# A change to a kernel

A Trainium2 kernel in raw Bass. Each change is traced through the code before it is run; then its result is given, and at the end why.

## The inputs

From the reference program:

~~~python
D_MODEL = 1024
BATCH = 1
SEQ = 256
DEPTH = 1
DEC_BATCH = 8
DEC_SEQ = 4
PAST_LEN = 2048
PAGE_SIZE = 128
A_HEADS = 8
A_HEAD_DIM = 64
A_WIDTH = A_HEADS * A_HEAD_DIM
DILATED = ((128, 1), (512, 4), (2048, 16))
WIN_MAX = max(w for w, _ in DILATED)
QB = 128
POOL_WINDOWS = (2, 4, 8, 16)
POOL_GROUPS = len(POOL_WINDOWS)
B_WIDTH = D_MODEL - A_WIDTH
POOL_GROUP_DIM = B_WIDTH // POOL_GROUPS
POOL_STATE = max(POOL_WINDOWS) - 1
MIX_IN = 3 * A_WIDTH + B_WIDTH
MIX_OUT = A_WIDTH + B_WIDTH
N_MEM = 256
X_HEADS = 4
X_HEAD_DIM = D_MODEL // X_HEADS
X_WIDTH = X_HEADS * X_HEAD_DIM
N_EXPERTS = 32
TOP_K = 4
D_FF = D_MODEL
SWIGLU_LIMIT = 7.0
SWIGLU_ALPHA = 1.702
MOE_BLOCK = 128
N_BUCKETS = 32
REL_MAX_DIST = WIN_MAX
RMS_EPS = 1e-6
NEG = -1e30
kernel_name = 'hybrid_dilated_pool_moe_decode_step'
_drawn_inputs = setup_inputs
def setup_inputs(seed: int = 0) -> dict:
    key = jax.random.key(seed)
    ks = iter(jax.random.split(key, 32))
    def nrm(shape, scale=1.0):
        return jax.random.normal(next(ks), shape, jnp.float32) * scale
    def gain(shape):
        return 1.0 + nrm(shape, 0.05)
    lb = min(WIN_MAX, PAST_LEN)
    return {
        'x_prompt': nrm((BATCH, SEQ, D_MODEL)),
        'x_sample': nrm((DEC_BATCH, DEC_SEQ, D_MODEL)),
        'cache_k_win': nrm((DEPTH, DEC_BATCH, lb, A_HEADS, A_HEAD_DIM)),
        'cache_v_win': nrm((DEPTH, DEC_BATCH, lb, A_HEADS, A_HEAD_DIM)),
        'state_pool': nrm((DEPTH, DEC_BATCH, POOL_STATE, B_WIDTH)),
        'cache_mem_k': nrm((DEPTH, DEC_BATCH, N_MEM, X_HEADS, X_HEAD_DIM)),
        'cache_mem_v': nrm((DEPTH, DEC_BATCH, N_MEM, X_HEADS, X_HEAD_DIM)),
        'mem_prompt': nrm((BATCH, N_MEM, D_MODEL)),
        'rel_bias': nrm((N_BUCKETS, A_HEADS), 0.5),
        'g_mix': gain((DEPTH, D_MODEL)),
        'w_in': nrm((DEPTH, D_MODEL, MIX_IN), D_MODEL ** -0.5),
        'w_pool': nrm((DEPTH, POOL_GROUPS, POOL_GROUP_DIM, POOL_GROUP_DIM), POOL_GROUP_DIM ** -0.5),
        'pool_scale': gain((DEPTH, B_WIDTH)),
        'w_out': nrm((DEPTH, MIX_OUT, D_MODEL), MIX_OUT ** -0.5),
        'g_mem': gain((DEPTH, D_MODEL)),
        'g_x': gain((DEPTH, D_MODEL)),
        'w_xq': nrm((DEPTH, D_MODEL, X_WIDTH), D_MODEL ** -0.5),
        'w_xk': nrm((DEPTH, D_MODEL, X_WIDTH), D_MODEL ** -0.5),
        'w_xv': nrm((DEPTH, D_MODEL, X_WIDTH), D_MODEL ** -0.5),
        'w_xo': nrm((DEPTH, X_WIDTH, D_MODEL), X_WIDTH ** -0.5),
        'g_ff': gain((DEPTH, D_MODEL)),
        'w_router': nrm((DEPTH, D_MODEL, N_EXPERTS), D_MODEL ** -0.5),
        'b_router': nrm((DEPTH, N_EXPERTS), 0.01),
        'w_gate_up': nrm((DEPTH, N_EXPERTS, D_MODEL, 2 * D_FF), D_MODEL ** -0.5),
        'b_gate_up': nrm((DEPTH, N_EXPERTS, 2 * D_FF), 0.01),
        'w_down': nrm((DEPTH, N_EXPERTS, D_FF, D_MODEL), D_FF ** -0.5),
        'b_down': nrm((DEPTH, N_EXPERTS, D_MODEL), 0.01),
        'g_final': gain((D_MODEL,)),
    }
def setup_inputs(seed=0):
    import zlib
    import numpy as np
    out = dict(_drawn_inputs(seed))
    spreads = {}
    factors = {'g_x': 3.142, 'b_gate_up': 8.0, 'b_down': 8.0}
    for name, (base, spread) in spreads.items():
        noise = np.random.default_rng([zlib.crc32(name.encode()), seed]).standard_normal(out[name].shape)
        drawn = base * np.exp(spread * noise) if base else spread * noise
        out[name] = __import__('jax').numpy.asarray(drawn.astype(out[name].dtype))
    for name, factor in factors.items():
        out[name] = (out[name] * factor).astype(out[name].dtype)
    return out
~~~

## The kernel

This version passes the check below. Parts that the changes do not touch are left out, as marked.

~~~python
import math
from contextlib import ExitStack
import concourse.bass as bass
import numpy as np
from concourse import mybir
P = 128
D = 1024
KC = D // P
SEQ, DEC_B, DEC_T = 256, 8, 4
NS = DEC_B * DEC_T
T = SEQ + NS
TOK = [(0, P), (P, P), (SEQ, NS)]
PAST = 2048
HEADS, HD = 8, 64
AW = HEADS * HD
NMEM, XH, XHD = 256, 4, 256
POOLW = (2, 4, 8, 16)
STATE = max(POOLW) - 1
EXPERTS, TOPK = 32, 4
CAP = 64
ROUNDS = -(-T // CAP)
STEPS = EXPERTS * ROUNDS
LOT = 4
NTAB = STEPS + 4
FAR = float(2 ** 20)
NEG = -1e30
EPS = 1e-6
BUCKETS = 32
TOEP = 384
def buckets(dist):
    half = BUCKETS // 2
    n = np.maximum(dist, 1).astype(np.float32)
    large = half + (np.log(n / np.float32(half)) / np.float32(math.log(PAST / half))
                    * np.float32(BUCKETS - half)).astype(np.int32)
    return np.where(dist < half, dist, np.minimum(large, BUCKETS - 1))
def bias_rows(dist, add):
    d = np.asarray(dist)
    out = np.zeros((BUCKETS + 1, d.size), np.float32)
    out[buckets(np.clip(d, 0, PAST)), np.arange(d.size)] = 1.0
    out[BUCKETS] = add
    return out
def constants():
# ... lines 43 to 65 left out
    return {
# ... lines 67 to 70 left out
        "c_first": np.tile(first.reshape(1, 64), (P, 1)).astype(np.float32),
        "c_ident": np.eye(P, dtype=np.float32),
        "c_before": (p[:, None] < p[None, :]).astype(np.float32),
        "c_iota": np.tile(np.arange(CAP, dtype=np.float32), (P, 2)),
        "c_expert": (np.arange(96)[:, None] % 32 == n[None, :] % 32).astype(np.float32),
    }
def build(nc, i, o):
    f32, bf16, u32, i32 = mybir.dt.float32, mybir.dt.bfloat16, mybir.dt.uint32, mybir.dt.int32
    ALU, ACT, AX = mybir.AluOpType, mybir.ActivationFunctionType, mybir.AxisListType
    ds = bass.ds
    ctx = ExitStack()
    with ctx:
        def sb(name, shape, dt=f32):
            return ctx.enter_context(nc.sbuf_tensor(name, shape, dt))
        def sem(name):
            return ctx.enter_context(nc.semaphore(name))
        toep_dram = nc.dram_tensor("toep_dram", (P, HEADS, TOEP), f32, kind="Internal").ap()
# ... lines 88 to 94 left out
        mv = sb("mv", [P, 2, D])
# ... lines 96 to 118 left out
        UP = STATE + SEQ
# ... lines 120 to 123 left out
        US = STATE + DEC_T
# ... lines 125 to 130 left out
        before = mkTf[:, 256:384]
# ... lines 132 to 140 left out
        S_ = [small[:, 128 * s:128 * s + 96].rearrange("p (k t h) -> p k t h", k=3, t=DEC_T) for s in range(2)]
# ... lines 142 to 198 left out
        MROWS = [P, P, 3 * NS]
        TURN = 7
        bank = [ctx.enter_context(nc.psum_tensor(f"bank{b}", [P, 512], f32)) for b in range(8)]
        sx_bank = bank[7]
        jobs = []
        def add(*name):
            jobs.append(name)
        add("bias_w"), add("bias_f")
        for t in range(3):
# ... lines 208 to 217 left out
        for t in range(3):
            add("trq", t), add("trk", t)
        add("fresh", 0), add("fresh", 1)
        add("state"), add("utp"), add("uts")
        for g in range(4):
            add("pool", g)
        COPIES = [7, 2, 1, 1, 1, 1, 1, 1, 2, 5, 2, 2, 6]
        ROUND_AT = {3: 1, 7: 2}
        UNITS = [(hp, qt) for hp in range(4) for qt in range(2)]
        add("s", 0, 0), add("s", 0, 1)
        FILL = {(b, lot): [] for b in range(DEC_B) for lot in range(2)}
        for t in range(2):
            for h in range(2):
                FILL[0, t].append(("trm", t, h))
        for n, (t, h) in enumerate([(0, 0), (0, 1), (1, 0), (1, 1)]):
            FILL[1 + n // 2, n % 2].append(("mk", t, h))
            FILL[3, n // 2].append(("trmk", t, h))
            FILL[3 + n, 1].append(("mv", t, h))
        add("qb", 0, 0), add("qb", 0, 1)
        for b in range(DEC_B):
# ... lines 238 to 263 left out
        XUNITS = [(hp, qt) for hp in range(2) for qt in range(2)]
# ... lines 265 to 285 left out
        def place(name):
            n = number[name]
            return n % TURN, n // TURN
        def take(pe, *name):
            b, use = place(name)
            if use:
                pe.wait_ge(bank_free[b], use)
            return bank[b], bank_full[b]
        def product(eng, *name):
            b, use = place(name)
            eng.wait_ge(bank_full[b], use + 1)
            return bank[b], bank_free[b]
        def read_out(eng, *name):
            b, use = place(name)
            eng.wait_ge(bank_free[b], use + 1)
        loaded = {}
        def load(eng, name, out, in_):
            eng.dma_start(out, in_).then_inc(loaded[name], 16)
# ... lines 304 to 308 left out
        wide_in = [sem(f"wide_in{k}") for k in range(KC)]
# ... lines 310 to 342 left out
        qparts_in = sem("qparts_in")
        toph = sem("toph")
        hots = sem("hots")
        gexp = sem("gexp")
        gmats = sem("gmats")
        most_in = sem("most_in")
        stored = {n: sem(f"stored_{n}") for n in ("copies", "kv", "pool", "mk", "mv", "y")}
        dve_done = sem("dve_done")
        act_done = sem("act_done")
        pool_done = sem("pool_done")
        onehot_in, pick_in, xe_in, xg_full, gc_in, uc_in, gu_in, sg_in, a_in, at_full, at_in, y_read = (
            sem(n) for n in ("onehot_in", "pick_in", "xe_in", "xg_full", "gc_in", "uc_in", "gu_in", "sg_in", "a_in", "at_full",
                             "at_in", "y_read"))
# ... lines 356 to 363 left out
        ROUTED = (0, 2, 1)
        BACK = [(0, 0), (2, None), (0, 1), (1, 0), (1, 1)]
        LAST = (2, 0, 1)
        KEEP = PAST - DEC_T
        pieces = []
        for b in range(DEC_B):
            for src, dst in (("cache_k_win", "k_win_sample"), ("cache_v_win", "v_win_sample")):
                for h in range(2):
                    pieces.append(tuple(ap.rearrange("s h d -> (s h d)").rearrange("(c a n) -> c a n", c=2, a=P)[h]
                                        for ap in (o[dst][0, b, 0:KEEP], i[src][0, b, DEC_T:PAST])))
        w_in = i["w_in"][0].rearrange("(k p) n -> k p n", p=P)
        def wch(name):
            return i[name][0].rearrange("(k p) n -> k p n", p=P)
        SLIM = ["w_xk", "w_xv", "w_out", "w_xq", "w_xo"]
        LEAVES = [0, 4, 1, 5, 2, 6, 3, 7]
        SLIM_LAST = [("mk", 1, 1), ("mv", 1, 1), ("out", 2), ("xq", 7), None]
        block = ctx.enter_context(nc.Block())
        @block.sync
        def _(sp):
            load(sp, "ident", ident[:, :], i["c_ident"])
            for t, (t0, n) in enumerate(TOK):
                src = i["x_prompt"][0, t0:t0 + n, :] if t < 2 else i["x_sample"].rearrange("b t d -> (b t) d")
                load(sp, f"x{t}", x[0:n, t, :], src)
            load(sp, "rel", rb[0:BUCKETS, :], i["rel_bias"])
            load(sp, "cbias", cb[:, 0:TOEP + 6 * P + 4 * NS], i["c_bias"])
            load(sp, "cfresh", fmask[:, :], i["c_fresh"])
            load(sp, "gcol", gcol[:, :, :], i["g_all"])
            for k in range(KC):
                sp.dma_start(wide[:, k, :], w_in[k]).then_inc(wide_in[k], 16)
            load(sp, "cfirst", bs, i["c_first"])
            load(sp, "state", state, i["state_pool"][0].rearrange("b s d -> (b s) d"))
            load(sp, "wpool", wpool, i["w_pool"][0].rearrange("g c e -> c g e"))
            load(sp, "pscale", pscale[:, :], i["pool_scale_col"])
            load(sp, "iota", iota[:, :], i["c_iota"])
            def copy(n):
                for _ in range(n):
                    dst, src = pieces.pop(0)
                    sp.dma_start(dst, src).then_inc(stored["copies"], 16)
            def slim_round(r):
                if r and r != 3:
                    b, use = place(SLIM_LAST[r - 1])
                    sp.wait_ge(bank_full[b], use + 1)
                src = wch(SLIM[r])
                for n, k in enumerate(LEAVES if r == 3 else range(KC)):
                    if r == 3:
                        sp.wait_ge(out_used, n // 2 + 1)
                    sp.dma_start(slim[:, k, :], src[k]).then_inc(slim_in[k], 16)
            slim_round(0)
            b, use = place(("tr1", 2, 1))
            sp.wait_ge(bank_full[b], use + 1)
            load(sp, "mem", hn[:, 0:2, :], i["mem_prompt"][0].rearrange("(t p) d -> p t d", p=P))
            copy(3)
            sp.wait_ge(toep_out, 32)
            skew = bass.AP(toep_dram.tensor, P - 1, [[HEADS * TOEP - 1, P], [TOEP, HEADS], [1, SEQ]])
            load(sp, "toep", bias, skew)
            copy(COPIES.pop(0) - 3)
            sp.wait_ge(stored["pool"], 48)
            load(sp, "diag", own, i["c_diag"])
            def window(dst, cache, b, s):
                src = cache[0, b]
                sp.dma_start(dst[:, 0:4, :], src[PAST - 512:PAST].rearrange("(p t) h d -> p t (h d)", p=P)).then_inc(s, 16)
                sp.dma_start(dst[:, 4:8, :], src.rearrange("(p t) h d -> p t (h d)", p=P)[:, 0:4, :]).then_inc(s, 16)
            b, use = place(("u", 3))
            sp.wait_ge(bank_full[b], use + 1)
            window(kwin[0], i["cache_k_win"], 0, k_in[0])
            window(vwin, i["cache_v_win"], 0, v_in)
            window(kwin[1], i["cache_k_win"], 1, k_in[1])
            copy(COPIES.pop(0))
            for b in range(1, DEC_B):
                if b + 1 < DEC_B:
                    sp.wait_ge(scored, b)
                    window(kwin[(b + 1) % 2], i["cache_k_win"], b + 1, k_in[(b + 1) % 2])
                if b in ROUND_AT:
                    slim_round(ROUND_AT[b])
                else:
                    copy(COPIES.pop(0))
                bb, use = place(("pv", b - 1))
                sp.wait_ge(bank_full[bb], use + 1)
                window(vwin, i["cache_v_win"], b, v_in)
            copy(COPIES.pop(0))
            sp.wait_ge(scored, DEC_B)
            def cache_mem(dst, name, b, s):
                sp.dma_start(dst, i[name][0, b].rearrange("(m p) h d -> p m (h d)", p=P)).then_inc(s, 16)
            for b in range(4):
                cache_mem(cmem[b], "cache_mem_k", b, ck_in[b])
            copy(COPIES.pop(0))
            slim_round(3)
            bb, use = place(("pvt", DEC_B - 1))
            sp.wait_ge(bank_full[bb], use + 1)
            for b in range(4):
                cache_mem(cmem[4 + b], "cache_mem_v", b, cv_in[b])
            for s in range(3):
                load(sp, f"braw{s}", braw[32 * s:32 * s + 32, :], i["b_gate_up"][0])
            for b in range(4, DEC_B):
                bb, use = place(("trck", b - 4, 1, 1))
                sp.wait_ge(bank_full[bb], use + 1)
                cache_mem(cmem[b - 4], "cache_mem_k", b, ck_in[b - 4])
                if b == 5:
                    copy(COPIES.pop(0))
            for b in range(4, DEC_B):
                bb, use = place(("trck", b, 1, 1))
                sp.wait_ge(bank_full[bb], use + 1)
                cache_mem(cmem[b - 4], "cache_mem_v", b, cv_in[b])
            slim_round(4)
            copy(COPIES.pop(0))
            read_out(sp, "xpt", 3)
            b, use = place(("xo_", 3))
            sp.wait_ge(bank_full[b], use + 1)
            load(sp, "xdiag", xown, i["c_xdiag"])
            load(sp, "before", before, i["c_before"])
            load(sp, "wr", wr, i["w_router"][0].rearrange("(p k) n -> p k n", k=KC))
            copy(COPIES.pop(0))
            b, use = place(("pvxt", 1))
            sp.wait_ge(bank_full[b], use + 1)
            load(sp, "bdn", bdn, i["b_down"][0])
            load(sp, "brow", brow, i["b_router"])
            load(sp, "expert", expert1, i["c_expert"])
            sp.wait_ge(stored["mv"], 16)
            load(sp, "gfin", gfin, i["g_final_rows"])
            def gate_up(e, c):
                rows = i["w_gate_up"][0, e].rearrange("e d n -> (e d) n") if not isinstance(e, int) else i["w_gate_up"][0, e]
                return rows.rearrange("(p k) n -> p k n", k=KC)[:, 2 * c:2 * c + 2, :]
            def down(e, h):
                rows = i["w_down"][0, e].rearrange("e d n -> (e d) n") if not isinstance(e, int) else i["w_down"][0, e]
                return rows[512 * h:512 * h + 512, :].rearrange("(p j) n -> p j n", j=4)
            def step0():
                sp.wait_ge(wide_used, 8)
                for c in range(4):
                    sp.dma_start(wide[:, 2 * c:2 * c + 2, :], gate_up(0, c)).then_inc(wide_in[2 * c], 16)
                copy(COPIES.pop(0))
                for h in range(2):
                    sp.wait_ge(slim_used, 4 * h + 4)
                    sp.dma_start(slim[:, 4 * h:4 * h + 4, :], down(0, h)).then_inc(slim_in[4 * h], 16)
            def step(e, n):
                for c in range(4):
                    sp.wait_ge(wide_used, 8 * n + 2 * c + 2)
                    sp.dma_start(wide[:, 2 * c:2 * c + 2, :], gate_up(ds(e, 1), c)).then_inc(wide_in[2 * c], 16)
                for h in range(2):
                    sp.wait_ge(slim_used, 8 * n + 4 * h + 4)
                    sp.dma_start(slim[:, 4 * h:4 * h + 4, :], down(ds(e, 1), h)).then_inc(slim_in[4 * h], 16)
            step0()
            copy(len(pieces))
            with sp.Fori(1, EXPERTS) as e:
                step(e, e)
            sp.wait_ge(most_in, 1)
            crowd = sp.value_load(most[0:1, 0:1], min_val=0, max_val=T)
            with sp.If(crowd > CAP):
                with sp.Fori(1, ROUNDS) as j:
                    with sp.Fori(0, EXPERTS) as e:
                        step(e, j * EXPERTS + e)
            for c, t in enumerate(LAST):
                n = TOK[t][1]
                sp.wait_ge(fin, c + 1)
                dst = o["y_prompt"][0, TOK[t][0]:TOK[t][0] + n, :] if t < 2 else o["y_sample"].rearrange("b t d -> (b t) d")
                sp.dma_start(dst, xout[t][0:n, :]).then_inc(stored["y"], 16)
            sp.wait_ge(stored["y"], 48)
            sp.wait_ge(stored["copies"], 16 * 4 * DEC_B)
        @block.gpsimd
        def _(pool):
            step = [0]
            def link(ins):
                step[0] += 1
                ins.then_inc(pool_done, 1)
                pool.wait_ge(pool_done, step[0])
            nc.gpsimd.memset(ones[:, :], 1.0).then_inc(consts, 1)
            pool.dma_start(o["pool_sample"][0, :, 0:STATE - DEC_T, :], i["state_pool"][0, :, DEC_T:STATE, :]).then_inc(stored["pool"], 16)
            gff_rows = i["g_all"][:, 3, :].rearrange("(b k) a -> a b k", k=KC)
            for a in range(KC):
                pool.dma_start(gff[16 * a:16 * a + 16, :], gff_rows[a], allow_slow_non_contiguous=True).then_inc(gff_in, 16)
            for h in range(HEADS):
                read_out(pool, "toep", h)
            pool.dma_start(toep_dram[:, 0:5, :], toep_sb[0]).then_inc(toep_out, 16)
            pool.dma_start(toep_dram[:, 5:8, :], toep_sb[1]).then_inc(toep_out, 16)
            for c, (kp, ks) in ((1, ("k_win_prompt", "k_win_sample")), (2, ("v_win_prompt", "v_win_sample"))):
                read_out(pool, "qkv", 0, c), read_out(pool, "qkv", 1, c), read_out(pool, "qkv", 2)
                pool.dma_start(o[kp][0, 0].rearrange("(t p) h d -> p t (h d)", p=P), qkvn[:, c, 0:2, :]).then_inc(stored["kv"], 16)
                pool.dma_start(o[ks][0, :, KEEP:PAST].rearrange("b t h d -> b t (h d)"),
                               qkvn[0:NS, c, 2, :]).then_inc(stored["kv"], 16)
            read_out(pool, "utp")
            pool.dma_start(o["pool_prompt"][0, 0], hn[0:STATE, 2, 0:512]).then_inc(stored["pool"], 16)
            read_out(pool, "uts")
            pool.dma_start(o["pool_sample"][0, :, STATE - DEC_T:STATE, :], hn[0:NS, 2, 512:1024]).then_inc(stored["pool"], 16)
            for b in range(DEC_B):
                pool.wait_ge(scored, b + 1)
                nc.gpsimd.partition_all_reduce(gm, mx, P, bass.bass_isa.ReduceOp.max).then_inc(gmax, 1)
                pool.wait_ge(zpart, b + 1)
                nc.gpsimd.partition_all_reduce(zz, zs, P, bass.bass_isa.ReduceOp.add).then_inc(zall, 1)
                if b in (3, 4):
                    if b == 3:
                        for t in range(2):
                            for h in range(2):
                                read_out(pool, "mk", t, h)
                        pool.dma_start(o["mem_k_prompt"][0, 0].rearrange("(t p) h d -> p t (h d)", p=P),
                                       hn[:, 0:2, :]).then_inc(stored["mk"], 16)
            for t in range(2):
                for h in range(2):
                    read_out(pool, "mv", t, h)
            pool.dma_start(o["mem_v_prompt"][0, 0].rearrange("(t p) h d -> p t (h d)", p=P), mv[:, :, :]).then_inc(stored["mv"], 16)
            for s in range(3):
                pool.wait_ge(loaded[f"braw{s}"], 16)
            link(nc.gpsimd.tensor_copy(parts, braw))
            for s in (1, 2):
                link(nc.gpsimd.tensor_tensor(braw[32 * s:32 * s + 32, :], braw[32 * s:32 * s + 32, :],
                                             parts[32 * s:32 * s + 32, :], ALU.subtract))
            for s in (1, 2):
                link(nc.gpsimd.tensor_copy(parts[32 * s:32 * s + 32, :], braw[32 * s:32 * s + 32, :]))
            link(nc.gpsimd.tensor_tensor(braw[64:96, :], braw[64:96, :], parts[64:96, :], ALU.subtract))
            nc.gpsimd.tensor_copy(parts[64:96, :], braw[64:96, :]).then_inc(parts_in, 1)
            pool.wait_ge(parts_in, 1)
            b_, use = place(("pvxt", 1))
            pool.wait_ge(bank_full[b_], use + 1)
            pool.wait_ge(normed, 9)
            link(nc.gpsimd.tensor_copy(hparts[0][:, 0, :], hn[:, 0, :]))
            link(nc.gpsimd.tensor_tensor(rest, hn[:, 0, :], hparts[0][:, 0, :], ALU.subtract))
            link(nc.gpsimd.tensor_copy(hparts[0][:, 1, :], rest))
            link(nc.gpsimd.tensor_tensor(rest, rest, hparts[0][:, 1, :], ALU.subtract))
            link(nc.gpsimd.tensor_copy(hparts[0][:, 2, :], rest))
            pool.wait_ge(tall, 1)
            pool.wait_ge(stored["mv"], 16)
            link(nc.gpsimd.tensor_copy(hparts2, hn[0:96, 2, :]))
            for s in (1, 2):
# ... lines 585 to 595 left out
                link(nc.gpsimd.tensor_copy(hparts[1][:, 0, c], hn[:, 1, c]))
                link(nc.gpsimd.tensor_tensor(rest[:, c], hn[:, 1, c], hparts[1][:, 0, c], ALU.subtract))
                link(nc.gpsimd.tensor_copy(hparts[1][:, 1, c], rest[:, c]))
                link(nc.gpsimd.tensor_tensor(rest[:, c], rest[:, c], hparts[1][:, 1, c], ALU.subtract))
                nc.gpsimd.tensor_copy(hparts[1][:, 2, c], rest[:, c]).then_inc(hparts_in, 1)
                pool.wait_ge(hparts_in, 2 + h)
            pool.wait_ge(stored["kv"], 64)
            pool.wait_ge(stored["pool"], 48)
            pool.wait_ge(stored["mk"], 16)
            pool.wait_ge(stored["mv"], 16)
        @block.scalar
        def _(act):
            A = nc.scalar.activation
            step = [0]
            def link(ins):
                step[0] += 1
                ins.then_inc(act_done, 1)
                act.wait_ge(act_done, step[0])
            def root(col, n, src, junk, wait_eps=False):
                link(A(junk, src, ACT.Square, accum_out=meansq[0:n, col:col + 1]))
                A(stat[0:n, col:col + 1], meansq[0:n, col:col + 1], ACT.Sqrt, bias=eps[0:n, :], scale=1.0 / D).then_inc(squares, 1)
            act.wait_ge(consts, 2)
# ... lines 618 to 620 left out
            for t in range(2):
# ... lines 622 to 624 left out
                for c in range(3):
                    ps, s = product(act, "qkv", t, c)
                    A(qkvn[:, c, t, :], ps[:, :], ACT.Copy, scale=HD ** -0.5 if c == 0 else 1.0).then_inc(s, 1)
            ps, s = product(act, "qkv", 2)
            for c in range(3):
                ins = A(qkvn[0:NS, c, 2, :], ps[NS * c:NS * c + NS, :], ACT.Copy, scale=HD ** -0.5 if c == 0 else 1.0)
            ins.then_inc(s, 1)
            for c in range(4):
# ... lines 633 to 639 left out
            for t, (t0, n) in enumerate(TOK):
                for name, dst in (("trq", qT), ("trk", kT)):
                    ps, s = product(act, name, t)
                    A(dst[:, :, t0:t0 + n], ps[:, :].rearrange("p (c n) -> p c n", n=P)[:, :, 0:n], ACT.Copy).then_inc(s, 1)
            ps, s = product(act, "state")
            A(uS[:, :, :, 0:STATE], ps[:, 0:480].rearrange("p (g b n) -> p g b n", g=4, n=STATE), ACT.Copy).then_inc(s, 1)
# ... lines 646 to 654 left out
            def unit_exp(u):
                nk = P * (UNITS[u][1] + 1)
                act.wait_ge(summed, 2 * u + 2)
                for h in range(2):
                    A(lg[u % 2][:, h, 0:nk], lg[u % 2][:, h, 0:nk], ACT.Exp, bias=stat[:, 8 + 4 * (u % 2) + h:9 + 4 * (u % 2) + h],
                      accum_out=stat[:, 10 + 4 * (u % 2) + h:11 + 4 * (u % 2) + h]).then_inc(expd, 1)
            def unit_pt(u):
                w = 2 * P * (UNITS[u][1] + 1)
                ps, s = product(act, "pt", u)
                A(pT[u % 2].rearrange("p c n -> p (c n)")[:, 0:w], ps[:, 0:w], ACT.Copy).then_inc(s, 1)
            def unit_out(u):
                hp, qt = UNITS[u]
                ps, s = product(act, "o", u)
                A(tb[:, hp, P * qt:P * qt + P], ps[:, 0:P], ACT.Copy).then_inc(s, 1)
# ... lines 669 to 671 left out
            def fill(name):
# ... lines 673 to 683 left out
                else:
                    A(mv[:, t, 512 * h:512 * h + 512], ps[:, :], ACT.Copy).then_inc(s, 1)
            def sample_exp(b):
                act.wait_ge(shifted, b + 1)
                A(pr[:, :, :, :], pp[:, :, :, :], ACT.Exp).then_inc(sexp, 1)
            def sample_out(b):
                ps, s = product(act, "pvt", b)
                c0 = SEQ + DEC_T * b
                A(tb[:, 0:4, c0:c0 + DEC_T], ps[:, 0:16].rearrange("p (c t) -> p c t", t=DEC_T), ACT.Copy).then_inc(s, 1)
            def late_rows(win, done):
                for s in range(4):
                    ins = A(win[32 * s:32 * s + 32, 8, :], win[96:128, s, :], ACT.Copy)
                ins.then_inc(done, 1)
            def late_keys(b):
                act.wait_ge(k_in[b % 2], 32 * (b // 2 + 1))
                late_rows(kwin[b % 2], late_k)
            def late_values(b):
                act.wait_ge(v_in, 32 * (b + 1))
                late_rows(vwin, late_v)
# ... lines 703 to 721 left out
            sample_exp(DEC_B - 1)
            act.wait_ge(stored["mk"], 16)
            act.wait_ge(stored["pool"], 48)
            for t, (t0, n) in enumerate(TOK):
                if t == 1:
# ... lines 727 to 730 left out
            def keys_in(b):
                for m in range(2):
                    ps, s = product(act, "trck", b, m, 0)
                    A(ktm[b % 2][:, 0:4, P * m:P * m + P], ps[:, :].rearrange("p (c n) -> p c n", n=P), ACT.Copy).then_inc(s, 1)
            act.wait_ge(stored["kv"], 64)
            keys_in(0), keys_in(1)
            for c in range(8):
# ... lines 738 to 785 left out
            def step_(n, i, pair):
                act.wait_ge(gc_in, n + 1)
                A(sg, gc, ACT.Sigmoid, scale=1.702).then_inc(sg_in, 1)
                if i % 2:
                    act.wait_ge(back_full, pair + 1)
                    A(back[i // 2], bank_b[:, 0:T], ACT.Copy).then_inc(back_in, 1)
                act.wait_ge(at_full, n + 1)
                A(aT.rearrange("p j h n -> p (j h n)"), bank_t[:, :], ACT.Copy).then_inc(at_in, 1)
                act.wait_ge(slim_used, 8 * n + 16)
                for h in range(2):
                    ins = A(ye[i // 2][CAP * (i % 2):CAP * (i % 2) + CAP, 512 * h:512 * h + 512], bank_y[CAP * h:CAP * h + CAP, :], ACT.Copy)
                ins.then_inc(y_read, 1)
# ... lines 798 to 811 left out
        def _(dve):
            V = nc.vector
            step = [0]
            def link(ins):
                step[0] += 1
                ins.then_inc(dve_done, 1)
                dve.wait_ge(dve_done, step[0])
            def inverse_root(col, n, count):
                dve.wait_ge(squares, count)
                r, v, w = stat[0:n, col:col + 1], meansq[0:n, col:col + 1], meansq[0:n, 40:41]
                V.tensor_scalar(v, v, 1.0 / D, EPS, ALU.mult, ALU.add)
                link(V.reciprocal(r, r))
                link(V.tensor_tensor(w, r, r, ALU.mult))
                link(V.tensor_tensor(w, w, v, ALU.mult))
                link(V.tensor_scalar(w, w, -0.5, 1.5, ALU.mult, ALU.add))
                link(V.tensor_tensor(r, r, w, ALU.mult))
            def norm(col, n, src, dst, count):
                inverse_root(col, n, count)
                V.tensor_scalar(dst, src, stat[0:n, col:col + 1], None, ALU.mult).then_inc(normed, 1)
            def norm_turned(t, n, count):
                norm(16 + t, n, x[0:n, t, :].rearrange("n (p k) -> n k p", k=KC), hn[0:n, t, :].rearrange("n (k p) -> n k p", p=P), count)
            def gained(name, dst, col, tiles=(0, 1, 2)):
                for t in tiles:
                    t0, n = TOK[t]
                    for h in range(2):
                        ps, s = product(dve, name, t, h)
                        V.tensor_tensor(dst[:, 4 * h:4 * h + 4, t0:t0 + n], ps[:, :].rearrange("p (c n) -> p c n", n=P)[:, :, 0:n],
                                        col[:, 4 * h:4 * h + 4].unsqueeze(2).broadcast_to([P, 4, n]), ALU.mult).then_inc(s, 1)
# ... lines 840 to 867 left out
            for h in range(2):
                ps, s = product(dve, "fresh", h)
                dst = bfr[:, :, :, :].rearrange("p b t (c h) -> p h c (b t)", h=2)[:, h]
                V.tensor_tensor(dst, dst, ps[0:NS, 0:128].rearrange("p (c q) -> p c q", q=NS), ALU.add).then_inc(s, 1)
            dve.wait_ge(loaded["cfirst"], 16)
            for c in range(4):
# ... lines 874 to 905 left out
            def share(u, n, nk):
                c = 10 + 4 * (u % 2)
                link(V.reciprocal(stat[:, c:c + 2], stat[:, c:c + 2]))
                V.tensor_tensor(lg[u % 2][:, :, 0:nk], lg[u % 2][:, :, 0:nk],
                                stat[:, c:c + 2].unsqueeze(2).broadcast_to([P, 2, nk]), ALU.mult).then_inc(scaled, 1)
# ... lines 911 to 916 left out
            def shift(b):
                dve.wait_ge(gmax, b + 1)
                s = S_[b % 2]
                V.tensor_tensor(pp[:, 0:3, :, :].rearrange("p k t h -> p k (t h)"), s.rearrange("p k t h -> p k (t h)"),
                                gm.unsqueeze(1).broadcast_to([P, 3, 32]), ALU.subtract)
                link(V.tensor_tensor(pp[0:NS, 3, :, :].rearrange("p t h -> p (t h)"), bfr[:, b, :, :].rearrange("p t h -> p (t h)"),
                                     gm[0:NS, :], ALU.subtract))
                dve.sem_inc(shifted, 1)
            def sums(b):
                dve.wait_ge(sexp, b + 1)
                V.tensor_reduce(zs, pr[:, :, :, :].rearrange("p k t h -> p (t h) k"), AX.X, ALU.add).then_inc(zpart, 1)
            def shares(b):
                dve.wait_ge(zall, b + 1)
                link(V.reciprocal(zz, zz))
                V.tensor_tensor(pr[:, :, :, :].rearrange("p k t h -> p k (t h)"), pr[:, :, :, :].rearrange("p k t h -> p k (t h)"),
                                zz.unsqueeze(1).broadcast_to([P, 4, 32]), ALU.mult).then_inc(prob, 1)
            def keep(b):
                if b:
                    b_, use = place(("pvt", b - 1))
                    dve.wait_ge(bank_full[b_], use + 1)
                else:
                    dve.wait_ge(loaded["diag"], 16)
                ps, s = product(dve, "pv", b)
                V.tensor_tensor(kept, ps[:, :], own[:, 0:AW], ALU.mult).then_inc(s, 1)
# ... lines 941 to 964 left out
            def residual(name, t, halves=(0, 1)):
                if t < 2:
                    n = P
                    for h in halves:
                        ps, s = product(dve, name, t, h)
                        dst = x[0:n, t, 512 * h:512 * h + 512]
                        V.tensor_tensor(dst, dst, ps[0:n, :], ALU.add).then_inc(s, 1)
                    return
                ps, s = product(dve, name, 2)
# ... lines 974 to 981 left out
            for t, (t0, n) in enumerate(TOK):
# ... lines 983 to 985 left out
                norm(5 + t, n, x[0:n, t, :], hn[0:n, t, :], 6 + t)
            dve.wait_ge(stored["kv"], 64)
            def keys_in(b):
                for m in range(2):
                    ps, s = product(dve, "trck", b, m, 1)
                    V.tensor_copy(ktm[b % 2][:, 4:8, P * m:P * m + P], ps[:, :].rearrange("p (c n) -> p c n", n=P)).then_inc(s, 1)
# ... lines 992 to 1009 left out
            def xmax(u):
                if u >= 2:
                    b_, use = place(("xpt", u - 2))
                    dve.wait_ge(bank_full[b_], use + 1)
                ps, _ = product(dve, "xs", u)
                c = 8 + 4 * (u % 2)
                V.tensor_reduce(stat[:, c:c + 2], ps[:, :].rearrange("p (h n) -> p h n", n=NMEM), AX.X, ALU.max, negate=True).then_inc(summed, 1)
# ... lines 1017 to 1028 left out
            def largest(t):
                n = TOK[t][1]
                ps, s = product(dve, "route", t)
                V.tensor_copy(logit[0:n, t, :], ps[0:n, 0:EXPERTS]).then_inc(s, 1)
                read_out(dve, "route", t)
                link(V.max(top[0:n, t, :], logit[0:n, t, :]))
                link(V.max_index(idx[0:n, t, :], top[0:n, t, :], logit[0:n, t, :]))
                link(V.tensor_copy(idxf[0:n, t, :], idx[0:n, t, :]))
                link(V.tensor_tensor(hot[0:n, t], iota[0:n, 0:EXPERTS].unsqueeze(1).broadcast_to([n, TOPK, EXPERTS]),
                                     idxf[0:n, t, 0:TOPK].unsqueeze(2).broadcast_to([n, TOPK, EXPERTS]), ALU.is_equal))
                V.tensor_reduce(msk[0:n, t, :], hot[0:n, t].rearrange("p k e -> p e k"), AX.X, ALU.add).then_inc(hots, 1)
            def slots(t):
                n = TOK[t][1]
                ps, s = product(dve, "pos", t)
                V.tensor_copy(posn[0:n, t, :], ps[0:n, 0:EXPERTS]).then_inc(s, 1)
                read_out(dve, "pos", t)
                link(V.scalar_tensor_tensor(out=table[0:n, t, 0:EXPERTS], in0=posn[0:n, t, :], scalar=FAR, in1=msk[0:n, t, :],
                                            op0=ALU.add, op1=ALU.mult))
                link(V.tensor_scalar(table[0:n, t, 0:EXPERTS], table[0:n, t, 0:EXPERTS], -FAR, None, ALU.add))
# ... lines 1048 to 1064 left out
            def pair_onehot(n):
                for t, m in enumerate(MROWS):
                    for a in range(2):
                        ins = V.tensor_scalar(onehot[0:m, t, CAP * a:CAP * a + CAP], iota[0:m, 0:CAP], table[0:m, t, ds(n + a, 1)],
                                              None, ALU.is_equal)
                ins.then_inc(onehot_in, 2)
# ... lines 1071 to 1076 left out
            def evac_xe(half, buf, bk=bank_x):
                V.tensor_tensor(xe[buf][:, 4 * half:4 * half + 4, :], bk[:, :].rearrange("p (k n) -> p k n", n=2 * CAP),
                                gff[:, 4 * half:4 * half + 4].unsqueeze(2).broadcast_to([P, 4, 2 * CAP]), ALU.mult).then_inc(xe_in, 1)
# ... lines 1080 to 1164 left out
        def _(pe):
            M = nc.tensor.matmul
            TR = nc.tensor.transpose
# ... lines 1168 to 1181 left out
            def transposes(name, count, tiles=(0, 1, 2)):
                for t in tiles:
                    t0, n = TOK[t]
                    pe.wait_ge(normed, count + t)
                    for h in range(2):
                        ps, s = take(pe, name, t, h)
                        for c in range(4):
                            ins = TR(ps[:, P * c:P * c + n], hn[0:n, t, 512 * h + P * c:512 * h + P * c + P], ident[0:n, 0:n])
                        ins.then_inc(s, 1)
            pe.wait_ge(loaded["ident"], 16)
            transposes("tr1", 1)
            for t in range(2):
                read_out(pe, "tr1", t, 0), read_out(pe, "tr1", t, 1)
                tk = [take(pe, "qkv", t, c) for c in range(3)]
                for k in range(KC):
                    if t == 0:
                        pe.wait_ge(wide_in[k], 16)
                    for c in range(3):
                        ins = M(tk[c][0][:, :], ta[:, k, P * t:P * t + P], wide[:, k, 512 * c:512 * c + 512], start=k == 0, stop=k == KC - 1)
# ... lines 1201 to 1250 left out
            def scores(u):
                hp, qt = UNITS[u]
                nk = P * (qt + 1)
                for h in range(2):
                    ps, s = take(pe, "s", u, h)
                    r = slice(64 * h, 64 * h + 64)
                    M(ps[:, 0:nk], qT[r, hp, P * qt:P * qt + P], kT[r, hp, 0:nk], start=True, stop=True).then_inc(s, 1)
# ... lines 1258 to 1260 left out
            def turned(u):
                hp, qt = UNITS[u]
                pe.wait_ge(scaled, u + 1)
                ps, s = take(pe, "pt", u)
                for h in range(2):
                    for c in range(qt + 1):
                        z = P * ((qt + 1) * h + c)
                        ins = TR(ps[:, z:z + P], lg[u % 2][:, h, P * c:P * c + P], ident[:, :])
                ins.then_inc(s, 1)
            def unit_values(u):
                hp, qt = UNITS[u]
                read_out(pe, "pt", u)
                ps, s = take(pe, "o", u)
                for h in range(2):
                    for c in range(qt + 1):
                        hd = 64 * (2 * hp + h)
                        ins = M(ps[64 * h:64 * h + 64, 0:P], vn[:, c, hd:hd + 64], pT[u % 2][:, (qt + 1) * h + c, :], start=c == 0, stop=c == qt)
                ins.then_inc(s, 1)
# ... lines 1279 to 1304 left out
            def fill(name):
# ... lines 1306 to 1312 left out
                elif kind in ("mk", "mv"):
# ... lines 1314 to 1316 left out
                    for k in range(KC):
                        if t == 0 and h == 0:
                            pe.wait_ge(slim_in[k], 16 if kind == "mk" else 32)
                        ins = M(ps[:, :], ta[:, k, P * t:P * t + P], slim[:, k, 512 * h:512 * h + 512], start=k == 0, stop=k == KC - 1)
                    ins.then_inc(s, 1)
# ... lines 1322 to 1341 left out
            def turn_values(b):
                read_out(pe, "pv", b)
                ps, s = take(pe, "pvt", b)
                for c in range(4):
                    ins = M(ps[:, 4 * c:4 * c + 4], kept[:, P * c:P * c + P], own[:, AW:AW + DEC_T], start=True, stop=True)
                ins.then_inc(s, 1)
            def row(b, t):
                ps, s = take(pe, "qb", b, t)
                r = DEC_T * b + t
                M(ps[:, :], rowsel[:, r:r + 1].broadcast_to([96, P]), qparts, start=True, stop=True).then_inc(s, 1)
# ... lines 1352 to 1379 left out
            def turn_keys(b):
                pe.wait_ge(ck_in[b % 4], 16 * (b // 4 + 1))
                for m in range(2):
                    for h in range(2):
                        ps, s = take(pe, "trck", b, m, h)
                        for c in range(4):
                            ins = TR(ps[:, P * c:P * c + P], cmem[b % 4][:, m, 512 * h + P * c:512 * h + P * c + P], ident[:, :])
                        ins.then_inc(s, 1)
# ... lines 1388 to 1398 left out
            def cross_scores(b):
                for m in range(2):
                    read_out(pe, "trck", b, m, 0), read_out(pe, "trck", b, m, 1)
                for c in range(2):
                    for h in range(XH):
                        q0 = 256 * (2 * h + c) + 32 * b
                        ins = M(sx_bank[32 * h:32 * h + 32, 0:NMEM], qm[:, q0:q0 + 32], ktm[b % 2][:, 2 * h + c, :],
                                start=b == 0 and c == 0, stop=b == DEC_B - 1 and c == 1)
                ins.then_inc(xs_full if b == DEC_B - 1 else xs_part, 1)
            pe.wait_ge(qm_in, 1)
            cross_scores(0)
# ... lines 1410 to 1413 left out
            def xscores(u):
                hp, qt = XUNITS[u]
                ps, s = take(pe, "xs", u)
                for h in range(2):
                    for c in range(2):
                        k = 2 * (2 * hp + h) + c
                        ins = M(ps[:, 256 * h:256 * h + 256], tb[:, k, P * qt:P * qt + P], mkT[:, k, :], start=c == 0, stop=c == 1)
                ins.then_inc(s, 1)
# ... lines 1422 to 1472 left out
            def route(t):
                t0, n = TOK[t]
                read_out(pe, "tr3", t, 0), read_out(pe, "tr3", t, 1)
                ps, s = take(pe, "route", t)
                for k in range(KC):
                    M(ps[0:n, 0:EXPERTS], tb[:, k, t0:t0 + n], wr[:, k, :], start=k == 0, stop=False)
                M(ps[0:n, 0:EXPERTS], ones[0:1, 0:n], brow, start=False, stop=True).then_inc(s, 1)
            def half_times(h, ks):
                tk = tile1[h]
                for k in ks:
                    ins = M(tk[0][:, :], ta[:, k, P:2 * P], slim[:, k, 512 * h:512 * h + 512], start=k == 0, stop=k == KC - 1)
                    if k == KC - 1:
                        ins.then_inc(tk[1], 1)
                    elif h:
                        ins.then_inc(slim_used, 1)
            def position(t):
                n = TOK[t][1]
                at = ROUTED.index(t)
                pe.wait_ge(hots, at + 1)
                ps, s = take(pe, "pos", t)
                for t_ in ROUTED[:at]:
                    m = TOK[t_][1]
                    M(ps[0:n, 0:EXPERTS], ones[0:m, 0:n], msk[0:m, t_, :], start=t_ == 0, stop=False)
                M(ps[0:n, 0:EXPERTS], before[0:n, 0:n], msk[0:n, t, :], start=at == 0, stop=True).then_inc(s, 1)
# ... lines 1497 to 1521 left out
            def gather(n, half, bk=bank_x):
                for k in range(4 * half, 4 * half + 4):
                    c = 2 * CAP * (k % 4)
                    for t in range(2):
                        for s in range(3):
                            M(bk[:, c:c + 2 * CAP], hparts[t][:, s, P * k:P * k + P], onehot[:, t, :], start=t == 0 and s == 0, stop=False)
                    ins = M(bk[:, c:c + 2 * CAP], hparts2[:, P * k:P * k + P], onehot[0:96, 2, :], start=False, stop=True)
                ins.then_inc(xg_full, 1)
# ... lines 1530 to 1556 left out
            def step_(n, i, pair, first=False):
# ... lines 1558 to 1565 left out
                for k in range(KC):
                    if k % 2 == 0:
                        pe.wait_ge(wide_in[k], 16 * n + 32)
                    for q, bk in enumerate((bank_g, bank_u)):
                        for h in range(2):
# ... lines 1571 to 1619 left out
_OUTS = [
# ... lines 1621 to 1627 left out
_PLAIN = ["x_prompt", "x_sample", "cache_k_win", "cache_v_win", "state_pool", "cache_mem_k", "cache_mem_v",
          "mem_prompt", "rel_bias", "w_in", "w_pool", "w_out", "w_xq", "w_xk", "w_xv", "w_xo", "w_router",
          "b_router", "w_gate_up", "b_gate_up", "w_down", "b_down"]
def kernel(**inputs):
# ... lines 1632 to 1642 left out
    ins = {n: nc.dram_tensor(f"in_{n}", a.shape, _mybir.dt.from_np(a.dtype), kind="ExternalInput").ap() for n, a in arrays.items()}
    outs = {n: nc.dram_tensor(f"out_{n}", shape, _mybir.dt.float32, kind="ExternalOutput").ap() for n, shape in _OUTS}
# ... lines 1645 to 1648 left out
~~~

## The check

Each version is built for the chip and then run in the instruction-level simulator with its race detector on. The run must end, and the outputs must be finite and agree with the reference within bounds. A version can fail by a data race, a semaphore race, a deadlock, NaN or inf, wrong values, a read of memory that it has not written, or a refusal by the build. The simulator fills memory that was never written with NaN and refuses most reads of bytes that still belong to an earlier tile. The race detector takes semaphore waits and drains, with what follows from them, as order. Queue order serves between TensorE's matmuls and transposes, except in the row-tile case below; on another engine it does not order a compute instruction's write after an earlier compute instruction's read, whatever the distance. It also counts as data races, when nothing orders them, two engines on one PSUM bank and 32-partition quadrant, reads included; two matmuls from different row tiles of one tiling mode into one bank and quadrant; and two Pool instructions in which different Q7 cores both read or both write the same 16 partitions, the cores being counted from each operand's start partition. A wait on an engine's compute instruction covers its earlier compute instructions. Most reads of SBUF or PSUM bytes last written under another tensor's name are refused, padding included.

## Change 1, to the kernel above

~~~diff
--- before.py
+++ after.py
@@ -221,7 +221,6 @@
         add("state"), add("utp"), add("uts")
         for g in range(4):
             add("pool", g)
-        COPIES = [7, 2, 1, 1, 1, 1, 1, 1, 2, 5, 2, 2, 6]
         ROUND_AT = {3: 1, 7: 2}
         UNITS = [(hp, qt) for hp in range(4) for qt in range(2)]
         add("s", 0, 0), add("s", 0, 1)
@@ -346,7 +345,8 @@
         gexp = sem("gexp")
         gmats = sem("gmats")
         most_in = sem("most_in")
-        stored = {n: sem(f"stored_{n}") for n in ("copies", "kv", "pool", "mk", "mv", "y")}
+        stored = {n: sem(f"stored_{n}") for n in ("kv", "pool", "mk", "mv", "y")}
+        moved_in = [sem("moved_in0"), sem("moved_in1")]
         dve_done = sem("dve_done")
         act_done = sem("act_done")
         pool_done = sem("pool_done")
@@ -368,8 +368,8 @@
         pieces = []
         for b in range(DEC_B):
             for src, dst in (("cache_k_win", "k_win_sample"), ("cache_v_win", "v_win_sample")):
-                for h in range(2):
-                    pieces.append(tuple(ap.rearrange("s h d -> (s h d)").rearrange("(c a n) -> c a n", c=2, a=P)[h]
+                for h in range(4):
+                    pieces.append(tuple(ap.rearrange("s h d -> (s h d)").rearrange("(c a n) -> c a n", c=4, a=16)[h]
                                         for ap in (o[dst][0, b, 0:KEEP], i[src][0, b, DEC_T:PAST])))
         w_in = i["w_in"][0].rearrange("(k p) n -> k p n", p=P)
         def wch(name):
@@ -395,10 +395,6 @@
             load(sp, "wpool", wpool, i["w_pool"][0].rearrange("g c e -> c g e"))
             load(sp, "pscale", pscale[:, :], i["pool_scale_col"])
             load(sp, "iota", iota[:, :], i["c_iota"])
-            def copy(n):
-                for _ in range(n):
-                    dst, src = pieces.pop(0)
-                    sp.dma_start(dst, src).then_inc(stored["copies"], 16)
             def slim_round(r):
                 if r and r != 3:
                     b, use = place(SLIM_LAST[r - 1])
@@ -412,11 +408,9 @@
             b, use = place(("tr1", 2, 1))
             sp.wait_ge(bank_full[b], use + 1)
             load(sp, "mem", hn[:, 0:2, :], i["mem_prompt"][0].rearrange("(t p) d -> p t d", p=P))
-            copy(3)
             sp.wait_ge(toep_out, 32)
             skew = bass.AP(toep_dram.tensor, P - 1, [[HEADS * TOEP - 1, P], [TOEP, HEADS], [1, SEQ]])
             load(sp, "toep", bias, skew)
-            copy(COPIES.pop(0) - 3)
             sp.wait_ge(stored["pool"], 48)
             load(sp, "diag", own, i["c_diag"])
             def window(dst, cache, b, s):
@@ -428,25 +422,20 @@
             window(kwin[0], i["cache_k_win"], 0, k_in[0])
             window(vwin, i["cache_v_win"], 0, v_in)
             window(kwin[1], i["cache_k_win"], 1, k_in[1])
-            copy(COPIES.pop(0))
             for b in range(1, DEC_B):
                 if b + 1 < DEC_B:
                     sp.wait_ge(scored, b)
                     window(kwin[(b + 1) % 2], i["cache_k_win"], b + 1, k_in[(b + 1) % 2])
                 if b in ROUND_AT:
                     slim_round(ROUND_AT[b])
-                else:
-                    copy(COPIES.pop(0))
                 bb, use = place(("pv", b - 1))
                 sp.wait_ge(bank_full[bb], use + 1)
                 window(vwin, i["cache_v_win"], b, v_in)
-            copy(COPIES.pop(0))
             sp.wait_ge(scored, DEC_B)
             def cache_mem(dst, name, b, s):
                 sp.dma_start(dst, i[name][0, b].rearrange("(m p) h d -> p m (h d)", p=P)).then_inc(s, 16)
             for b in range(4):
                 cache_mem(cmem[b], "cache_mem_k", b, ck_in[b])
-            copy(COPIES.pop(0))
             slim_round(3)
             bb, use = place(("pvt", DEC_B - 1))
             sp.wait_ge(bank_full[bb], use + 1)
@@ -458,21 +447,17 @@
                 bb, use = place(("trck", b - 4, 1, 1))
                 sp.wait_ge(bank_full[bb], use + 1)
                 cache_mem(cmem[b - 4], "cache_mem_k", b, ck_in[b - 4])
-                if b == 5:
-                    copy(COPIES.pop(0))
             for b in range(4, DEC_B):
                 bb, use = place(("trck", b, 1, 1))
                 sp.wait_ge(bank_full[bb], use + 1)
                 cache_mem(cmem[b - 4], "cache_mem_v", b, cv_in[b])
             slim_round(4)
-            copy(COPIES.pop(0))
             read_out(sp, "xpt", 3)
             b, use = place(("xo_", 3))
             sp.wait_ge(bank_full[b], use + 1)
             load(sp, "xdiag", xown, i["c_xdiag"])
             load(sp, "before", before, i["c_before"])
             load(sp, "wr", wr, i["w_router"][0].rearrange("(p k) n -> p k n", k=KC))
-            copy(COPIES.pop(0))
             b, use = place(("pvxt", 1))
             sp.wait_ge(bank_full[b], use + 1)
             load(sp, "bdn", bdn, i["b_down"][0])
@@ -490,7 +475,6 @@
                 sp.wait_ge(wide_used, 8)
                 for c in range(4):
                     sp.dma_start(wide[:, 2 * c:2 * c + 2, :], gate_up(0, c)).then_inc(wide_in[2 * c], 16)
-                copy(COPIES.pop(0))
                 for h in range(2):
                     sp.wait_ge(slim_used, 4 * h + 4)
                     sp.dma_start(slim[:, 4 * h:4 * h + 4, :], down(0, h)).then_inc(slim_in[4 * h], 16)
@@ -502,7 +486,6 @@
                     sp.wait_ge(slim_used, 8 * n + 4 * h + 4)
                     sp.dma_start(slim[:, 4 * h:4 * h + 4, :], down(ds(e, 1), h)).then_inc(slim_in[4 * h], 16)
             step0()
-            copy(len(pieces))
             with sp.Fori(1, EXPERTS) as e:
                 step(e, e)
             sp.wait_ge(most_in, 1)
@@ -517,7 +500,8 @@
                 dst = o["y_prompt"][0, TOK[t][0]:TOK[t][0] + n, :] if t < 2 else o["y_sample"].rearrange("b t d -> (b t) d")
                 sp.dma_start(dst, xout[t][0:n, :]).then_inc(stored["y"], 16)
             sp.wait_ge(stored["y"], 48)
-            sp.wait_ge(stored["copies"], 16 * 4 * DEC_B)
+            sp.wait_ge(moved_in[0], 16 * 4 * DEC_B)
+            sp.wait_ge(moved_in[1], 16 * 4 * DEC_B)
         @block.gpsimd
         def _(pool):
             step = [0]
@@ -530,10 +514,22 @@
             gff_rows = i["g_all"][:, 3, :].rearrange("(b k) a -> a b k", k=KC)
             for a in range(KC):
                 pool.dma_start(gff[16 * a:16 * a + 16, :], gff_rows[a], allow_slow_non_contiguous=True).then_inc(gff_in, 16)
+            moved = [0]
+            def copies(n):
+                for _ in range(n):
+                    lane = moved_in[moved[0] % 2]
+                    if moved[0] > 1:
+                        pool.wait_ge(lane, 16 * (moved[0] // 2))
+                    dst, src = pieces.pop(0)
+                    pool.dma_start(dst, src).then_inc(lane, 16)
+                    moved[0] += 1
+            pool.wait_ge(wide_in[1], 16)
+            copies(12)
             for h in range(HEADS):
                 read_out(pool, "toep", h)
             pool.dma_start(toep_dram[:, 0:5, :], toep_sb[0]).then_inc(toep_out, 16)
             pool.dma_start(toep_dram[:, 5:8, :], toep_sb[1]).then_inc(toep_out, 16)
+            copies(3)
             for c, (kp, ks) in ((1, ("k_win_prompt", "k_win_sample")), (2, ("v_win_prompt", "v_win_sample"))):
                 read_out(pool, "qkv", 0, c), read_out(pool, "qkv", 1, c), read_out(pool, "qkv", 2)
                 pool.dma_start(o[kp][0, 0].rearrange("(t p) h d -> p t (h d)", p=P), qkvn[:, c, 0:2, :]).then_inc(stored["kv"], 16)
@@ -543,11 +539,14 @@
             pool.dma_start(o["pool_prompt"][0, 0], hn[0:STATE, 2, 0:512]).then_inc(stored["pool"], 16)
             read_out(pool, "uts")
             pool.dma_start(o["pool_sample"][0, :, STATE - DEC_T:STATE, :], hn[0:NS, 2, 512:1024]).then_inc(stored["pool"], 16)
+            copies(3)
             for b in range(DEC_B):
                 pool.wait_ge(scored, b + 1)
                 nc.gpsimd.partition_all_reduce(gm, mx, P, bass.bass_isa.ReduceOp.max).then_inc(gmax, 1)
+                copies(1)
                 pool.wait_ge(zpart, b + 1)
                 nc.gpsimd.partition_all_reduce(zz, zs, P, bass.bass_isa.ReduceOp.add).then_inc(zall, 1)
+                copies(1)
                 if b in (3, 4):
                     if b == 3:
                         for t in range(2):
@@ -559,6 +558,7 @@
                 for h in range(2):
                     read_out(pool, "mv", t, h)
             pool.dma_start(o["mem_v_prompt"][0, 0].rearrange("(t p) h d -> p t (h d)", p=P), mv[:, :, :]).then_inc(stored["mv"], 16)
+            copies(12)
             for s in range(3):
                 pool.wait_ge(loaded[f"braw{s}"], 16)
             link(nc.gpsimd.tensor_copy(parts, braw))
@@ -569,6 +569,7 @@
                 link(nc.gpsimd.tensor_copy(parts[32 * s:32 * s + 32, :], braw[32 * s:32 * s + 32, :]))
             link(nc.gpsimd.tensor_tensor(braw[64:96, :], braw[64:96, :], parts[64:96, :], ALU.subtract))
             nc.gpsimd.tensor_copy(parts[64:96, :], braw[64:96, :]).then_inc(parts_in, 1)
+            copies(8)
             pool.wait_ge(parts_in, 1)
             b_, use = place(("pvxt", 1))
             pool.wait_ge(bank_full[b_], use + 1)
@@ -599,6 +600,7 @@
                 link(nc.gpsimd.tensor_tensor(rest[:, c], rest[:, c], hparts[1][:, 1, c], ALU.subtract))
                 nc.gpsimd.tensor_copy(hparts[1][:, 2, c], rest[:, c]).then_inc(hparts_in, 1)
                 pool.wait_ge(hparts_in, 2 + h)
+            copies(len(pieces))
             pool.wait_ge(stored["kv"], 64)
             pool.wait_ge(stored["pool"], 48)
             pool.wait_ge(stored["mk"], 16)
~~~

### Trace

1. The hunks in order.
 - `COPIES` is removed.
 - `stored["copies"]` is dropped, and the two semaphores `moved_in[0]` and `moved_in[1]` are added.
 - `pieces` is cut as four quarters of 16 rows instead of two halves of 128 rows.
 - `copy` on the sync queue goes, and so do its calls: after `mem`, `toep`, the first windows, the window loop, after the loop, the `cmem` loads, the b == 5 load, `slim_round(4)`, `wr`, in `step0` and after it.
 - The final sync wait becomes two waits for 512.
 - Pool gains `copies(n)`, a wait on `wide_in[1]`, and calls of 12, 3, 3, 1+1 per sample, 12, 8 and the rest.
 - No SBUF tensor, PSUM bank or shape of a compute operand changes.

2. Geometry of the pieces. `KEEP` = 2048 - 4 = 2044, so one sample holds 2044 × 512 = 1,046,528 elements.
 - Old: 2 × 128 × 4088 = 1,046,528. New: 4 × 16 × 16352 = 1,046,528, so the division is exact.
 - `[h]` with h in 0..3 picks elements h × 261,632 onward, and the last quarter ends at exactly 1,046,528.
 - Source and destination are cut by the same expression, so element n of one goes to element n of the other. The source starts at row `DEC_T` and the destination at row 0, as before.
 - One row is 16352 × 4 = 65,408 bytes, which stays under 65,536. An outer dimension of 16 also divides over 16 engines.
 The quarters tile the range with no gap or overlap.

3. Is a DRAM-to-DRAM copy legal on this queue? The Trainium skill's DMA page lists plain copies issued from GpSimd as software-generated. The kernel already issues `pool.dma_start(o["pool_sample"]..., i["state_pool"]...)` from Pool. There is no cast, since these are float32 caches in and float32 outputs. The descriptors are few, about 16 rows a side. No operand rule is broken.

4. Count of pieces: 8 samples × 2 caches × 4 = 64. Pool takes 12 + 3 + 3 = 18, then 2 × 8 = 16 in the loop (34), then 12 (46), then 8 (54). `copies(len(pieces))` evaluates after those pops and takes 10, making 64.
 - `pieces` is a plain Python list consumed while tracing. The calls sit in Python loops, not in a device loop, and nothing printed on the sync queue pops from it any more.
 - The old pops were 7+2+5+1+2+5+2+2+6 = 32, the whole old list, so no other engine held a share of the copies.
 Every piece is issued once.

5. Lane arithmetic. `lane = moved_in[moved[0] % 2]`, with the wait `16 * (moved[0] // 2)` when `moved[0] > 1`.
 - Piece 0: lane 0, no wait. Piece 1: lane 1, no wait.
 - Piece 2: lane 0, waits for 16, which is piece 0 in full. Piece 3: lane 1, waits for 16, piece 1.
 - Piece 30: lane 0, waits for 240. The earlier pieces there are 0, 2, ..., 28, fifteen of them, or 240.
 - Piece 63: lane 1, waits for 496, which is 31 pieces.
 Could partial engine increments of two DMAs meet one wait, the shared-semaphore hazard that the DMA page warns of? Each wait demands everything issued so far on that lane, so no second DMA is in flight on it. Only one increment set can satisfy each wait.

6. The final waits. `sp.wait_ge(moved_in[0], 16 * 4 * DEC_B)` asks for 512. Each lane carries 32 pieces × 16 = 512, so both waits need every increment. They come after `stored["y"]`, and Pool needs nothing from the sync queue after that point. The last two copies are therefore covered although Pool's own lines end without a wait for them.

7. The new wait `pool.wait_ge(wide_in[1], 16)`. Who increments it? The w_in loop does `.then_inc(wide_in[k], 16)` for k = 0..7 once. The later loads use `wide_in[2 * c]`, i.e. 0, 2, 4 and 6, and `step_` waits only at `k % 2 == 0`. On the printed lines index 1 goes from 0 to 16 once. The sync queue reaches that load after `ident`, `x`, `rel`, `cbias`, `cfresh` and `gcol`, with no wait before it. Nothing in that prefix depends on Pool, so Pool is released.

8. Can the delay on Pool close a cycle? The first `copies(12)` waits only on its own DMAs, which read external inputs and write external outputs.
 - The sync queue stops at `toep_out` for 32, which Pool raises after the twelve pieces. By then `wide_in` is already issued, and the lane waits need no engine but the DMA engines.
 - `stored["pool"]` for 48 comes before `copies(3)` of the third group, and its three DMAs are all issued by then.
 - In the sample loop, `gmax` is raised by an instruction issued before `copies(1)`, so `shift(b)` proceeds. `zpart` then follows from vector and scalar work, and `zall` is issued before the second `copies(1)`.
 - `copies(12)` stands after the `mem_v_prompt` store is issued, so `stored["mv"]` still arrives. `copies(8)` delays `hparts` only.
 Pool is never asked to wait for something that waits on a later Pool instruction because of these lines.

9. What did the removed `copy` calls carry? Their body was only `sp.dma_start(...).then_inc(stored["copies"], 16)`, with no wait. Every sync wait around them stays, among them `toep_out`, `stored["pool"]`, `scored`, the `bank_full` waits, `wide_used`, `slim_used`. No load loses a guard, and no wait elsewhere counted `stored["copies"]` in the printed code.

10. Do the copies touch memory shared with others? Pieces write rows 0..2043 of `k_win_sample` and `v_win_sample`. The other writers are the `ks` stores to `KEEP:PAST`, rows 2044..2047, so they are disjoint. The sources `cache_k_win` and `cache_v_win` are also read by `window`, and reads with reads do not conflict. No SBUF operand is involved, so the `partition_all_reduce` pairs gain no new Q7 core overlap. Their orders, `scored` to `gmax` and `zpart` to `zall`, are unchanged.

11. Neighbours on Pool. `link` counts `pool_done` with its own `step`, and `copies` adds nothing to that count. Between `parts_in` being raised and awaited, eight DMAs and lane waits are inserted, and the wait still follows. The locals `dst`, `src` and `lane` live in the helper, so the loop's `b` is not overwritten. `moved_in` is defined before both blocks.

12. Semaphores grow by one net, against the 256 on the core, of which some are reserved. The full total cannot be formed because some definitions are left out, but the printed ones leave room. The left-out Pool lines 585 to 595 lie before the last `copies` and do not bear on the lanes.

13. Weighing: no fault was found. The riskiest new element is two alternating completion counters on a stream of 64 DMAs. It is closed by `pool.wait_ge(lane, 16 * (moved[0] // 2))`, which drains the lane before each reuse. The next riskiest is the output coverage, closed by 4 × 16 × 16352 = 1,046,528. The forecast is that the version passes.

Verdict before the run: it passes the check (chance of passing: 92 in 100).

### Result

The version passed the check. It also gave the right result on a Trainium2 chip.

## Why change 1 passed

A near version failed with a semaphore race:

~~~text
SemaphoreRace: Pool (I-380) waits for semaphore $207 stored_copies >= 16, which can be met by Pool (I-377) (incremented it to 16) and also by Pool (I-378) (incremented it to 32): on hardware the wait may pass after either.
~~~

From that version to this one:

~~~diff
--- before.py
+++ after.py
@@ -346,5 +346,6 @@
         gmats = sem("gmats")
         most_in = sem("most_in")
-        stored = {n: sem(f"stored_{n}") for n in ("copies", "kv", "pool", "mk", "mv", "y")}
+        stored = {n: sem(f"stored_{n}") for n in ("kv", "pool", "mk", "mv", "y")}
+        moved_in = [sem("moved_in0"), sem("moved_in1")]
         dve_done = sem("dve_done")
         act_done = sem("act_done")
@@ -500,5 +501,6 @@
                 sp.dma_start(dst, xout[t][0:n, :]).then_inc(stored["y"], 16)
             sp.wait_ge(stored["y"], 48)
-            sp.wait_ge(stored["copies"], 16 * 8 * DEC_B)
+            sp.wait_ge(moved_in[0], 16 * 4 * DEC_B)
+            sp.wait_ge(moved_in[1], 16 * 4 * DEC_B)
         @block.gpsimd
         def _(pool):
@@ -516,8 +518,9 @@
             def copies(n):
                 for _ in range(n):
+                    lane = moved_in[moved[0] % 2]
                     if moved[0] > 1:
-                        pool.wait_ge(stored["copies"], 16 * (moved[0] - 1))
+                        pool.wait_ge(lane, 16 * (moved[0] // 2))
                     dst, src = pieces.pop(0)
-                    pool.dma_start(dst, src).then_inc(stored["copies"], 16)
+                    pool.dma_start(dst, src).then_inc(lane, 16)
                     moved[0] += 1
             pool.wait_ge(wide_in[1], 16)
~~~

The risky place is the completion counting of 64 copies that Pool now issues itself, two in flight at a time.

In the near version all of them raised one semaphore, `stored["copies"]`, and the wait before piece n asked for `16 * (moved[0] - 1)`. Before piece 2 that is 16, while pieces 0 and 1 are both in flight. The message reports this: `stored_copies >= 16` can be met by I-377 (to 16) and also by I-378 (to 32). I-377 and I-378 are likely pieces 0 and 1. The rule comes from the message. The DMA page of the Trainium skill supports it: two DMAs in flight that share a semaphore can fill each other's count, so each in-flight slot needs its own.

Here `lane = moved_in[moved[0] % 2]` separates the two slots, and `pool.wait_ge(lane, 16 * (moved[0] // 2))` asks for everything issued so far on that lane. Piece 2 waits for 16 on lane 0, where only piece 0 was issued; piece 63 waits for 496 on lane 1, after 31 pieces. At the end each lane holds 32 × 16 = 512, which the sync queue's two waits for `16 * 4 * DEC_B` require in full.

The chip run also gave the right result.

The trace in hindsight. Step 5 decided it: each lane wait equals all increments issued on that lane, so only one DMA per lane is ever outstanding. Step 6 closes the tail at 512 per lane. The recounts hold: 4 × 16 × 16352 = 1,046,528; 18 + 16 + 12 + 8 + 10 = 64; 65,408 bytes a row; 32 old pieces.

Step 12's total rests partly on left-out definitions, and step 7 speaks of `wide_in[1]` on the printed lines only; the result settles both, as well as step 8's doubt about a cycle through `toep_out`.

To carry over. When DMAs of one queue overlap, check for each wait that its value equals the sum of all increments issued so far on that semaphore, or that each increment left out is ordered after those counted; with two unordered DMAs kept in flight, that takes a separate semaphore per slot.
